# A change to a kernel

A Trainium2 kernel in raw Bass. Each change is traced through the code before it is run; then its result is given, and at the end why.

## The inputs

From the reference program:

~~~python
D_MODEL = 1024
BATCH = 1
SEQ = 256
DEPTH = 1
N_MIXERS = 2
RMS_EPS = 1e-5
SSD_EXPAND = 2
SSD_D_INNER = SSD_EXPAND * D_MODEL
SSD_HEADDIM = 64
SSD_N_HEADS = SSD_D_INNER // SSD_HEADDIM
SSD_N_GROUPS = 4
SSD_HEADS_PER_GROUP = SSD_N_HEADS // SSD_N_GROUPS
SSD_D_STATE = 128
SSD_D_CONV = 4
SSD_CHUNK = 128
SSD_GN = SSD_N_GROUPS * SSD_D_STATE
SSD_CONV_DIM = SSD_D_INNER + 2 * SSD_GN
SSD_IN_DIM = SSD_D_INNER + SSD_CONV_DIM + SSD_N_HEADS
DA_HEAD_DIM = 64
DA_N_HEADS = D_MODEL // (2 * DA_HEAD_DIM)
DA_Q_BLOCK = 128
MEM_LEN = 256
XA_N_HEADS = 4
XA_HEAD_DIM = D_MODEL // XA_N_HEADS
N_EXPERTS = 32
TOP_K = 4
D_FF = D_MODEL
SWIGLU_LIMIT = 7.0
SWIGLU_ALPHA = 1.702
MOE_BLOCK = 256
N_SSD_LAYERS = (DEPTH + N_MIXERS - 1) // N_MIXERS
N_DA_LAYERS = DEPTH // N_MIXERS
kernel_name = 'hybrid_ssd_diffattn_memxattn_moe'
~~~

The reference program's inputs, by name, type and shape:

~~~text
x: float32 [1, 256, 1024]
mem: float32 [1, 256, 1024]
mixer_norm: float32 [1, 1024]
xattn_norm: float32 [1, 1024]
mem_norm: float32 [1, 1024]
ffn_norm: float32 [1, 1024]
ssd_w_in: float32 [1, 1024, 5152]
ssd_conv_w: float32 [1, 4, 3072]
ssd_conv_b: float32 [1, 3072]
ssd_dt_bias: float32 [1, 32]
ssd_a_log: float32 [1, 32]
ssd_d: float32 [1, 32]
ssd_norm: float32 [1, 2048]
ssd_w_out: float32 [1, 2048, 1024]
da_w_qkv: float32 [0, 1024, 3072]
da_lambda_q1: float32 [0, 64]
da_lambda_k1: float32 [0, 64]
da_lambda_q2: float32 [0, 64]
da_lambda_k2: float32 [0, 64]
da_subln: float32 [0, 128]
da_w_o: float32 [0, 1024, 1024]
xa_w_q: float32 [1, 1024, 1024]
xa_w_kv: float32 [1, 1024, 2048]
xa_w_o: float32 [1, 1024, 1024]
moe_w_router: float32 [1, 1024, 32]
moe_b_router: float32 [1, 32]
moe_w_gate_up: float32 [1, 32, 1024, 2048]
moe_b_gate_up: float32 [1, 32, 2048]
moe_w_down: float32 [1, 32, 1024, 1024]
moe_b_down: float32 [1, 32, 1024]
final_norm: float32 [1024]
~~~

## The kernel

This version passes the check below. Parts that the changes do not touch are left out, as marked.

~~~python
from contextlib import ExitStack
import concourse.bass as bass
from concourse import mybir
F32 = mybir.dt.float32
F32R = mybir.dt.float32r
I32 = mybir.dt.int32
U32 = mybir.dt.uint32
ALU = mybir.AluOpType
ACT = mybir.ActivationFunctionType
AX_X = mybir.AxisListType.X
ds = bass.ds
P = 128
SEQ = 256
TC = SEQ // P
D = 1024
KD = D // P
DI = 2048
HEADS, HD, GROUPS, HPG = 32, 64, 4, 8
GW_ = DI // GROUPS
NCONV = 3072 // P
XH, XHD = 4, 256
NE, TOPK = 32, 4
SLOTS = 64
# ... lines 24 to 31 left out
WP = 4096
EP = 2048
GP, DP = 4, 2
RSLOTS = 8
MIDDLE = 8
HSLOTS = 4
def build(nc, x, mem, mixer_norm, xattn_norm, mem_norm, ffn_norm, w_in, conv_w, conv_b, dt_bias, a_log,
          d_skip, ssd_norm, w_out, xa_w_q, xa_w_kv, xa_w_o, w_router, b_router, w_gate_up, b_gate_up,
          w_down, b_down, final_norm, out):
    with ExitStack() as ctx:
        def sb(name, shape, dt=F32):
            return ctx.enter_context(nc.sbuf_tensor(name, shape, dt))
        def sem(name):
            return ctx.enter_context(nc.semaphore(name))
# ... lines 46 to 48 left out
        ring, ring_at = big("ring", (RSLOTS + HSLOTS) * EP)
        wring, wring_at = big("wring", 3 * WP)
        mid, mid_at = big("mid", HSLOTS * EP)
        hs, hs_at = big("hs", 4096)
        sq_at = hs_at + 4 * 2048
        def part(base, first, end, r=None, **sizes):
            v = base[:, first:end]
            return v.rearrange(r, **sizes) if r else v
        h = part(hs, 0, 2048, r="p (t n) -> p t n", t=TC)
        sq = part(hs, 2048, 4096)
# ... lines 59 to 70 stand in the diff
        yb = part(ring, 4096, 8192, r="p (t n) -> p t n", t=TC)
        xd = part(ring, 8192, 12288, r="p (t n) -> p t n", t=TC)
        uTh = part(uth, 0, 4096, r="p (k s) -> p k s", k=16)
# ... lines 74 to 81 stand in the diff
        btok = part(ring, 18432, 18944, r="p (g n) -> p g n", g=GROUPS)
        xde = part(ring, 18944, 19456)
# ... lines 84 to 96 stand in the diff
        eq = part(sq, 1024, 1280)
        lgT = part(sq, 1280, 1536)
        pr = part(ring, 6144, 8192, r="p (t h m) -> p t h m", t=TC, h=XH)
        prT = part(mid, 4096, 6144, r="p (h c s) -> p h c s", h=XH, c=2)
        wslot = [part(wring, WP * s, WP * (s + 1)) for s in range(3)]
        xs = part(wring, 0, 1024, r="p (m j s) -> p m j s", m=KD, j=2)
        act = part(wring, 1024, 1536, r="p (k s) -> p k s", k=KD)
# ... lines 104 to 106 left out
        sg = part(wring, 2304, 2816, r="p (j h s) -> p j h s", j=4, h=2)
        bdn = part(wring, 3072, 4096)
        g_fin = part(wring, 3072, 4096)
        xn = part(wring, 4096, 6144, r="p (t n) -> p t n", t=TC)
# ... lines 111 to 118 stand in the diff
        convw_c, convb_c, g_mix, g_xa, g_mem, g_ssd, g_rt = 0, 96, 120, 128, 136, 144, 160
        bguT = sb("bguT", [P, NE * 16])
        small = sb("small", [P, 3, HEADS])
        b_rt = sb("b_rt", [P, NE])
        eps = sb("eps", [P, 1])
        warm = sb("warm", [P, 1])
        nrm = sb("nrm", [P, 6, 2])
        rst = sb("rst", [P, 6, 2])
        dtv = sb("dtv", [P, TC, HEADS])
        dta = sb("dta", [P, TC, HEADS])
# ... lines 129 to 135 stand in the diff
        lg = sb("lg", [P, TC, NE])
        mx8 = sb("mx8", [P, TC, 8])
        ix8 = sb("ix8", [P, TC, 8], U32)
# ... lines 139 to 154 left out
        ps = [ctx.enter_context(nc.psum_tensor(f"ps{b}", [P, 512], F32)) for b in range(8)]
        (ld_x, ld_mem, ld_rows, ld_small, ld_bg, ld_g, ld_bdn, ld_wdt, ld_wrt, cst_step, cst_done) = (
            sem(n) for n in ("ld_x", "ld_mem", "ld_rows", "ld_small", "ld_bg", "ld_g", "ld_bdn", "ld_wdt",
                             "ld_wrt", "cst_step", "cst_done"))
        w_ready = [sem(f"w_ready{s}") for s in range(3)]
        g_ready = [sem(f"g_ready{s}") for s in range(2 * GP)]
        d_ready = [sem(f"d_ready{s}") for s in range(DP)]
        dl_ready = [sem(f"dl_ready{s}") for s in range(2 * DP)]
        (par_ps, par_sb, std, normed, nt_ps, nt_dve, nt_act, dt_ps, dt_e, dt_s, da_ok, ac_ps,
         u_ps, conv_done, silu_done, z_ps, z_done, xs_ps, xs_done, bt_ps, bt_sb, dec_in, dec_ok) = (
            sem(n) for n in ("par_ps", "par_sb", "std", "normed", "nt_ps", "nt_dve",
# ... lines 166 to 174 stand in the diff
            sem(n) for n in ("q_ps", "q_sb", "sc_ps", "nmax", "pexp", "pn_ok", "pT_ps", "pT_sb", "pv_ps",
                             "pv_sb"))
        (rt_ps, lmax, rexp, mask_ok, gate_ok, rank_ps, cnt_ps, val_ok, pos_ps, pick_ok, lst_ps, lst_ok) = (
            sem(n) for n in ("rt_ps", "lmax", "rexp", "mask_ok", "gate_ok", "rank_ps", "cnt_ps", "val_ok",
                             "pos_ps", "pick_ok", "lst_ps", "lst_ok"))
        fadd, ld_gf, wh_ok, wl_ok, xz_hi, oh_ok = (
            sem(n) for n in ("fadd", "ld_gf", "wh_ok", "wl_ok", "xz_hi", "oh_ok"))
        tap_ok = sem("tap_ok")
        dtT_ps, dtT_sb = sem("dtT_ps"), sem("dtT_sb")
        hT_ps, hT_act, hT_dve, wrt_ok, lgT_ok, lg_ps, mask4_ok, first_ps, first_xs = (
            sem(n) for n in ("hT_ps", "hT_act", "hT_dve", "wrt_ok", "lgT_ok", "lg_ps", "mask4_ok", "first_ps",
                             "first_xs"))
        sums_ok = sem("sums_ok")
        hot_first, gT_ps, gT_ok = sem("hot_first"), sem("gT_ps"), sem("gT_ok")
        (hot_ok, gath_a, gath_b, xsa_ok, xsb_ok, gu_used, gus_act, gus_dve, t_ps, gate_b, up_b, sg_ok, act_ok, dn_used, y_ok,
         scat_ok, st_ps, sT_ok, fin_ps, fsum, stdf, o_ok, ld_out) = (
            sem(n) for n in ("hot_ok", "gath_a", "gath_b", "xsa_ok", "xsb_ok", "gu_used", "gus_act", "gus_dve", "t_ps", "gate_b",
# ... lines 192 to 200 left out
        pieces += [cols(xa_w_kv, 0, 512 * 3)]
        pieces += [cols(xa_w_q, 0, 512 * n) for n in range(2)]
        pieces += [cols(xa_w_o, 0, 512 * n) for n in range(2)]
# ... lines 204 to 210 stand in the diff
            if n < KV_PIECE[0]:
                return z_ps, 2 * (n - W_Z) + 2
            if n in KV_PIECE:
                return kv_ps, 2 * KV_PIECE.index(n) + 2
# ... lines 215 to 228 stand in the diff
        def wloads(n):
            return n // 3 + 1 if n < W_O else (W_O // 3 + 2, W_O // 3 + 1)[n - W_O]
        def w_parts(n, k):
            base, slot = HI_AT[SPLIT.index(n)][k // 4]
            c0 = EP * slot + 512 * (k % 4)
            return base[:, c0:c0 + 512], wlo[:, WP * wslot_of(n) + 512 * k:WP * wslot_of(n) + 512 * (k + 1)]
        def w_half(n, half):
            base, slot = HI_AT[SPLIT.index(n)][half]
            c0 = WP * wslot_of(n) + EP * half
# ... lines 238 to 254 left out
        def load_gate_up(sp, e, odd, s):
            n = GP * odd + s
            sp.dma_start(gu_w(n), gu_dram[e, s, :, :, :]).then_inc(g_ready[n], 16)
# ... lines 258 to 261 left out
        def _(sp):
# ... lines 263 to 272 left out
            sp.dma_start(vb[:, :, :], mem.rearrange("(t p) d -> p t d", p=P)).then_inc(ld_mem, 16)
            for n, v in enumerate((dt_bias, a_log, d_skip)):
                sp.dma_start(small[:, n, :], v.partition_broadcast(P)).then_inc(ld_small, 16)
            sp.dma_start(b_rt[:, :], b_router.partition_broadcast(P)).then_inc(ld_small, 16)
            sp.dma_start(wrt[:, :, :], w_router.rearrange("(k p) n -> p k n", p=P)).then_inc(ld_wrt, 16)
# ... lines 278 to 298 stand in the diff
            load_gate_up(sp, 1, 1, 3)
            sp.dma_start(bdn[0:NE, :], b_down).then_inc(ld_bdn, 16)
            def reload_gate_up(e, i, c):
                for s in range(GP):
                    sp.wait_ge(gu_used, 2 * GP * i + (GP * (c - 2) + s + 1))
                    load_gate_up(sp, e, c % 2, s)
# ... lines 305 to 337 left out
        def _(pool):
# ... lines 339 to 361 left out
            pool.wait_ge(da_ok, 1)
            pool.wait_ge(z_ps, 8)
            for i in range(2 * GROUPS):
# ... lines 365 to 373 stand in the diff
            def take(n):
                pe.wait_ge(w_ready[wslot_of(n)], 16 * wloads(n))
                return wpiece(n)
# ... lines 377 to 380 left out
            def norm_transposes(n, src, bank0=0, filler=None):
                for t in range(TC):
                    pe.wait_ge(normed, 2 * n + t + 1)
                    for b in range(4):
# ... lines 385 to 387 left out
                        if t == TC - 1:
                            last.then_inc(nt_ps, 1)
                    if t == 0 and filler:
                        filler(t)
            def await_nt(n):
                pe.wait_ge(nt_dve, 4 * n + 4)
                pe.wait_ge(nt_act, 4 * n + 4)
# ... lines 395 to 413 left out
            def project_T(n, banks, src, done, guard):
                w = take(n)
                for b in range(2):
                    guard(b)
                    for m in range(2):
                        for k in range(KD):
                            c0 = (2 * b + m) * P
# ... lines 421 to 423 left out
            def split_tokens(n, t, bank, x_hl, k0=0, ks=range(KD), start=True, stop=True):
                xh, xl = x_hl
                for k in ks:
                    if k % 4 == 0:
                        pe.wait_ge(wl_ok, 2 * SPLIT.index(n) + k // 4 + 1)
                    wh, wl = w_parts(n, k)
# ... lines 430 to 434 left out
            def split_T(n, banks, x_hl, done, guard):
                for b in range(2):
                    guard(b)
                    for m in range(2):
                        for k in range(KD):
                            if k % 4 == 0:
                                pe.wait_ge(wl_ok, 2 * SPLIT.index(n) + k // 4 + 1)
                            wh, wl = w_parts(n, k)
                            c0, dst = (2 * b + m) * P, ps[banks[b]][:, SEQ * m:SEQ * (m + 1)]
# ... lines 444 to 453 left out
            def x_tokens(q):
                pe.wait_ge(silu_done, 2 * q + 6)
                for t in range(TC):
# ... lines 457 to 460 left out
                    last.then_inc(xs_ps, 1)
            for q in range(4):
                for half in range(2):
                    for t in range(TC):
# ... lines 465 to 470 left out
                        if half == 1:
                            last.then_inc(z_ps, 1)
# ... lines 473 to 481 left out
            for g in range(GROUPS):
                last = tr(ps[7][:, P * g:P * (g + 1)], bcT[:, g, 0:P], ident)
            last.then_inc(bt_ps, 1)
            pe.wait_ge(da_ok, 1)
            for c in range(TC):
                mm(ps[6][:, 32 * c:32 * c + 32], tri, dta[:, c, :], start=True, stop=True)
# ... lines 488 to 520 stand in the diff
                g, c = i // 2, i % 2
                pe.wait_ge(mt_ok, i + 1)
                if i:
                    pe.wait_ge(y_read, i)
                for j in range(HPG):
                    c0 = GW_ * g + HD * j
                    last = mm(ps[5][:, HD * j:HD * (j + 1)], mt[:, i % 2, j, :], xd[:, c, c0:c0 + HD],
                              start=True, stop=True)
                if c == 0:
                    pe.wait_ge(xde_ok, g + 1)
                    pe.wait_ge(bt_sb, 1)
                    if g == 0:
                        pe.wait_ge(dec_in, 1)
# ... lines 534 to 540 stand in the diff
            for i in range(2 * GROUPS):
                for _ in range(KV_FILL[i]):
                    keys_values(quarter)
                    quarter += 1
                if i + 1 < 2 * GROUPS:
                    prep(i + 1)
# ... lines 547 to 553 stand in the diff
                pe.wait_ge(un_ok, 2 * (j // 2) + 2)
                if j >= 4:
                    pe.wait_ge(ut_lo, j - 3)
                for k in (2 * j, 2 * j + 1):
                    for t in range(TC):
                        at_ = (k % 2) * SEQ + t * P
                        last = tr(ps[(j + 2) % 4][:, at_:at_ + P], yb[:, t, k * P:(k + 1) * P], ident)
                last.then_inc(ut_ps, 1)
            pe.wait_ge(y_read, 8)
            for kh in range(2):
                pe.wait_ge(ut_lo, 4 * kh + 4)
                for n, t in ((0, 0), (0, 1), (1, 0), (1, 1)) if kh == 0 else ((0, 0), (1, 0), (0, 1), (1, 1)):
                    last = split_tokens(W_OUT + 2 * kh + n, t, 4 + 2 * n + t, (uTh, uTl), k0=KD * kh,
                                        start=kh == 0, stop=kh == 1)
                    if t == 1 or kh == 1:
                        last.then_inc(wo_ps, 1)
            keys_values(12)
            keys_values(13)
            pe.wait_ge(kv_sb, 7)
# ... lines 573 to 576 left out
            for hd in range(XH):
                pe.wait_ge(q_sb, hd + 1)
# ... lines 579 to 585 left out
            for hd in range(XH):
                if hd == XH - 1:
                    pe.wait_ge(kv_sb, 8)
                pe.wait_ge(pn_ok, 2 * hd + 2)
                for mc in range(2):
                    for t in range(TC):
                        at_ = mc * SEQ + t * P
                        last = tr(ps[4 + hd][:, at_:at_ + P], pr[:, t, hd, P * mc:P * (mc + 1)], ident)
                last.then_inc(pT_ps, 1)
            for hd in range(XH):
                pe.wait_ge(pT_sb, hd + 1)
# ... lines 597 to 603 stand in the diff
            def ffn_transposes(t):
                for half in range(2):
                    pe.wait_ge(h_ok, 4 + 2 * t + half + 1)
                    for k in range(4 * half, 4 * half + 4):
                        last = tr(ps[2 * t + half][:, P * (k % 4):P * (k % 4 + 1)], h[:, t, P * k:P * (k + 1)], ident)
                    last.then_inc(hT_ps, 1)
            for n in range(2):
                for t in range(TC):
                    split_tokens(W_O + n, t, 4 + 2 * n + t, xo).then_inc(wo_ps, 1)
# ... lines 613 to 632 left out
            mm(ps[1][:, NE:2 * NE], ones, mask[:, 0, :], start=False, stop=True).then_inc(rank_ps, 1)
            G_BANK, D_BANK = 3, 2
            def first_gather(j):
                for half in range(2):
                    bank = ps[G_BANK if j else (D_BANK, G_BANK)[half]]
                    for m in range(4):
                        k = 4 * (m // 2) + 2 * half + m % 2
                        c0 = SLOTS * (4 * half * j + m)
# ... lines 641 to 663 left out
            def gate_up(i, c):
                first = isinstance(i, int) and 2 * i + c == 0
                for s in range(GP):
# ... lines 667 to 673 left out
                    for kk in range(2):
                        m = 4 * (s // 2) + 2 * kk + s % 2
                        for a in range(2):
                            for half in range(2):
                                c0 = 1024 * a + 512 * half
# ... lines 679 to 681 left out
            def transposes(i, c):
                pe.wait_ge(gus_act, 2 * i + (c + 1))
                pe.wait_ge(gus_dve, 2 * i + (c + 1))
                for a in range(2):
                    for j in range(4):
                        c0 = 512 * a + P * j
# ... lines 688 to 780 left out
        def _(act_):
            def fn(out_, in_, func, **kw):
                return nc.scalar.activation(out_, in_, func, **kw)
            act_.dma_start(rows_a[0:96, :], conv_w.rearrange("j (c p) -> (j c) p", p=P)).then_inc(ld_rows, 16)
            act_.dma_start(rows_a[96:120, :], conv_b.rearrange("(c p) -> c p", p=P)).then_inc(ld_rows, 16)
            for r0, v in ((0, mixer_norm), (8, xattn_norm)):
                act_.dma_start(rows_b[r0:r0 + KD, :], v.rearrange("(c p) -> c p", p=P)).then_inc(ld_rows, 16)
            def norm_stats(n, src, junk):
                for t in range(TC):
# ... lines 790 to 793 left out
                    fn(nrm[:, n, t:t + 1], nrm[:, n, t:t + 1], ACT.Sqrt, bias=eps[:, 0:1],
                       scale=1.0 / D).then_inc(std, 1)
# ... lines 796 to 798 left out
            def norm_out(n, dst, gains, bank0=0):
                for k in range(4, KD):
                    act_.wait_ge(nt_ps, 4 * n + k // 2 + 1)
                    src = ps[bank0 + k // 2][:, SEQ * (k % 2):SEQ * (k % 2 + 1)]
                    scale = 1.0 if gains is None else parT[:, gains + k:gains + k + 1]
                    fn(dst[:, k, :], src, ACT.Copy, scale=scale).then_inc(nt_act, 1)
            def w_hi(n, half):
                i = SPLIT.index(n)
                act_.wait_ge(w_ready[wslot_of(n)], 16 * wloads(n))
                if HI_FREE[i]:
                    signal, count = HI_FREE[i][half]
                    act_.wait_ge(signal, count)
                raw_, hi, _ = w_half(n, half)
                fn(hi, raw_, ACT.Copy).then_inc(wh_ok, 1)
# ... lines 813 to 818 left out
            act_.wait_ge(nt_dve, 4)
            act_.drain()
            fn(xz[0], xT[:, :, :], ACT.Copy).then_inc(xz_hi, 1)
            def tap(n):
                p, b = n // 2, n % 2
                c0 = (16 + 4 * p if p < 2 else 4 * (p - 2)) + 2 * b
                act_.wait_ge(u_ps, n + 1)
                if n >= 4:
                    act_.wait_ge(silu_done, n - 3)
                for m in range(2):
                    w = convw_c + 3 * NCONV + c0 + m
                    last = fn(cv[:, n % 4, m, :], ps[2 * (p % 2) + b][:, SEQ * m:SEQ * (m + 1)], ACT.Identity,
                              scale=parT[:, w:w + 1], bias=parT[:, convb_c + c0 + m:convb_c + c0 + m + 1])
                last.then_inc(tap_ok, 1)
            w_hi(1, 0)
            w_hi(1, 1)
            tap(0)
            w_hi(2, 0)
            w_hi(2, 1)
            tap(1)
            act_.wait_ge(ld_mem, 16)
# ... lines 840 to 846 stand in the diff
                if 2 <= n < 11:
                    tap(n + 1)
                if 2 <= n < 10:
                    w_hi(3 + (n - 2) // 2, n % 2)
                act_.wait_ge(conv_done, n + 1)
                p, b = n // 2, n % 2
                dst = bcT[:, 4 * p + 2 * b:4 * p + 2 * b + 2, :] if p < 2 else \
                    uT[:, 4 * (p - 2) + 2 * b:4 * (p - 2) + 2 * b + 2, :]
                fn(dst, cv[:, n % 4, :, :], ACT.Silu).then_inc(silu_done, 1)
# ... lines 856 to 868 stand in the diff
            act_.wait_ge(dec_in, 1)
            fn(dec[:, :, :], dec[:, :, :], ACT.Exp).then_inc(dec_ok, 1)
            def square_u(i):
                g, c = i // 2, i % 2
                u = slice(GW_ * g, GW_ * (g + 1))
                act_.wait_ge(u_ok, i + 1)
                fn(zs[:, c, u], yb[:, c, u], ACT.Square, accum_out=ssu[:, i:i + 1])
# ... lines 876 to 882 stand in the diff
                if i < 4:
                    fn(kT[:, 2 * i:2 * i + 2, :], src.rearrange("p (m s) -> p m s", m=2),
# ... lines 885 to 896 stand in the diff
            square_u(2 * GROUPS - 1)
            act_.drain()
            fn(rsu[:, :], ssu[:, :], ACT.Sqrt, bias=eps[:, 0:1], scale=1.0 / GW_).then_inc(stdu, 1)
            w_hi(W_OUT, 0)
            w_hi(W_OUT, 1)
            for half in range(sum(KV_FILL) // 2, 6):
                kv_out(half)
                if half == 4:
                    w_hi(W_OUT + 1, 0)
            for j in range(8):
                act_.wait_ge(ut_ps, j + 1)
                for k in (2 * j, 2 * j + 1):
                    last = fn(uTh[:, k, :], ps[(j + 2) % 4][:, SEQ * (k % 2):SEQ * (k % 2 + 1)], ACT.Copy,
                              scale=parT[:, g_ssd + k:g_ssd + k + 1])
                last.then_inc(ut_hi, 1)
            w_hi(W_OUT + 1, 1)
# ... lines 913 to 918 stand in the diff
            for b in range(4):
                act_.wait_ge(nt_ps, 8 + b + 1)
                for k in (2 * b, 2 * b + 1):
                    last = fn(xq[0][:, k, :], ps[b][:, SEQ * (k % 2):SEQ * (k % 2 + 1)], ACT.Copy,
                              scale=parT[:, g_xa + k:g_xa + k + 1])
                last.then_inc(nt_act, 1)
# ... lines 925 to 927 left out
            for b in range(4):
                act_.wait_ge(q_ps, b + 1)
                fn(qT[:, 2 * b:2 * b + 2, :], ps[4 + b][:, :].rearrange("p (m s) -> p m s", m=2), ACT.Copy,
                   scale=XHD ** -0.5).then_inc(q_sb, 1)
            for hd in range(XH):
                act_.wait_ge(nmax, hd + 1)
# ... lines 934 to 939 left out
            for hd in range(XH):
                act_.wait_ge(pv_ps, hd + 1)
                fn(xo[0][:, 2 * hd:2 * hd + 2, :], ps[hd][:, :].rearrange("p (m s) -> p m s", m=2),
                   ACT.Copy).then_inc(oh_ok, 1)
# ... lines 944 to 947 left out
            def first_out(j):
                for half in range(2):
# ... lines 950 to 953 left out
                    src = ps[3 if j else 2 + half][:, 256 * half * j:256 * half * j + 256]
                    fn(xs[:, 4 * half:4 * half + 4, j, :], src.rearrange("p (m c) -> p m c", m=4),
                       ACT.Copy).then_inc((xsa_ok, xsb_ok)[half] if j else first_xs, 1)
            def tokens_out(i, pair, half):
                act_.wait_ge((gath_a, gath_b)[half], i + (pair + half))
                fn(xs[:, 4 * half:4 * half + 4, :, :].rearrange("p m j c -> p (m j c)"), ps[3][:, :],
                   ACT.Copy).then_inc((xsa_ok, xsb_ok)[half], 1)
            def scatter_out(i, c):
                act_.wait_ge(st_ps, 2 * i + c)
                fn(scatT[:, :], ps[2][:, 0:SEQ], ACT.Copy).then_inc(sT_ok, 1)
            def gate_out(i, c):
                act_.wait_ge(gu_used, 2 * GP * i + GP * (c + 1))
                fn(gus[:, 0:512].rearrange("p (j q) -> p j q", j=4), ps[0][:, :].rearrange("p (q j) -> p j q", j=4),
                   ACT.Copy).then_inc(gus_act, 1)
            def sigmoid(i, c):
                act_.wait_ge(gate_b, 2 * i + (c + 1))
                fn(sg[:, :, :, :], gu[:, 0, :, :, :], ACT.Sigmoid, scale=ALPHA).then_inc(sg_ok, 1)
            def down_out(i, c):
                act_.wait_ge(dn_used, 2 * DP * i + DP * (c + 1))
                fn(ysb[:, :], ps[2][:, :], ACT.Copy).then_inc(y_ok, 1)
            def hT_out(t):
                act_.wait_ge(hT_ps, 2 * t + 1)
                fn(xr[:, 0:4, P * t:P * (t + 1)], ps[2 * t][:, :].rearrange("p (k s) -> p k s", k=4),
                   ACT.Copy).then_inc(hT_act, 1)
# ... lines 978 to 1035 left out
            for t in range(TC):
# ... lines 1037 to 1041 left out
                fn(rst[:, 4, t:t + 1], rst[:, 4, t:t + 1], ACT.Sqrt, bias=eps[:, 0:1],
                   scale=1.0 / D).then_inc(stdf, 1)
        @block.vector
        def _(dve):
# ... lines 1046 to 1065 left out
            def norm_out(n, dst, gains, bank0=0):
                for k in range(4):
                    dve.wait_ge(nt_ps, 4 * n + k // 2 + 1)
                    src = ps[bank0 + k // 2][:, SEQ * (k % 2):SEQ * (k % 2 + 1)]
                    if gains is None:
                        v.tensor_copy(dst[:, k, :], src).then_inc(nt_dve, 1)
                    else:
                        v.tensor_scalar(dst[:, k, :], src, parT[:, gains + k:gains + k + 1], None,
                                        ALU.mult).then_inc(nt_dve, 1)
            def w_lo(n, half):
                raw_, hi, lo_ = w_half(n, half)
                dve.wait_ge(wh_ok, 2 * SPLIT.index(n) + half + 1)
                v.tensor_tensor(lo_, raw_, hi.bitcast(F32), ALU.subtract).then_inc(wl_ok, 1)
# ... lines 1079 to 1085 left out
            def conv(n):
                p, b = n // 2, n % 2
                c0 = (16 + 4 * p if p < 2 else 4 * (p - 2)) + 2 * b
                dve.wait_ge(tap_ok, n + 1)
                for j in (2, 1, 0):
                    if j < 2:
                        dve.drain()
                    for m in range(2):
                        w = convw_c + j * NCONV + c0 + m
                        back = 3 - j
                        src = ps[2 * (p % 2) + b][:, SEQ * m:SEQ * (m + 1) - back]
# ... lines 1097 to 1105 left out
            v.tensor_copy(dtT, ps[6][:, 0:SEQ]).then_inc(dtT_sb, 1)
# ... lines 1107 to 1116 left out
            v.tensor_tensor(dta[:, :, :], dta[:, :, :], dtv[:, :, :], ALU.subtract).then_inc(dt_e, 1)
# ... lines 1118 to 1127 left out
            for n in (15, 13, 11, 9, 7, 5, 3):
                dve.drain()
                v.scalar_tensor_tensor(out=acm[:, :, :], in0=acm[:, :, :], scalar=1.0 / n, in1=dtb_[:, :, :],
                                       op0=ALU.add, op1=ALU.mult)
            dve.drain()
            v.scalar_tensor_tensor(out=dta[:, :, :], in0=acm[:, :, :], scalar=1.0, in1=dta[:, :, :],
                                   op0=ALU.add, op1=ALU.mult)
            dve.drain()
            v.scalar_tensor_tensor(out=dtv[:, :, :], in0=dta[:, :, :], scalar=2.0, in1=dtv[:, :, :],
# ... lines 1137 to 1145 stand in the diff
            for n in range(3, 12):
                if n == 8:
                    for t in range(TC):
                        norm_chunk(1, t, vb, vb)
                if 3 <= n < 11:
                    w_lo(3 + (n - 3) // 2, (n - 3) % 2)
# ... lines 1152 to 1158 stand in the diff
                return ap.unsqueeze(2).to_broadcast([P, HPG, HD])
            for n in range(8):
                q, t = n // 2, n % 2
                hs, cs = slice(HPG * q, HPG * (q + 1)), slice(GW_ * q, GW_ * (q + 1))
                if q < 2:
                    w_lo(W_Z + q + 2, t)
                dve.wait_ge(xs_ps, n + 1)
# ... lines 1166 to 1185 stand in the diff
                gs, hs = slice(GW_ * g, GW_ * (g + 1)), slice(HPG * g, HPG * (g + 1))
                if c == 0:
                    dve.wait_ge(dec_ok, 1)
                    v.tensor_tensor(by_head(xde), by_head(xd[:, 0, gs]), spread(dec[:, 0, hs]),
                                    ALU.mult).then_inc(xde_ok, 1)
                dve.wait_ge(exp_ok, i + 1)
                v.tensor_tensor(mt[:, i % 2, :, :], mt[:, i % 2, :, :],
# ... lines 1193 to 1198 stand in the diff
                v.tensor_tensor(yb[:, c, gs], yb[:, c, gs], ps[5][:, :], ALU.add).then_inc(y_read, 1)
                if c == 1:
                    dve.drain()
                    v.tensor_tensor(yb[:, c, gs], yb[:, c, gs], ytmp, ALU.add)
                dve.drain()
                v.tensor_tensor(yb[:, c, gs], yb[:, c, gs], zs[:, c, gs], ALU.mult).then_inc(u_ok, 1)
# ... lines 1205 to 1207 left out
            for i in range(2 * GROUPS):
                g, c = i // 2, i % 2
                gs = slice(GW_ * g, GW_ * (g + 1))
                v.tensor_scalar(yb[:, c, gs], yb[:, c, gs], rsu[:, i:i + 1], None, ALU.mult).then_inc(un_ok, 1)
# ... lines 1212 to 1221 left out
            w_lo(W_OUT + 1, 1)
            for n in (2, 3):
                w_lo(W_OUT + n, 0)
                w_lo(W_OUT + n, 1)
            def add_out(first, t, step=1):
                for n in range(2):
# ... lines 1228 to 1233 stand in the diff
            w_lo(W_Q, 0)
            for b in range(4):
                dve.wait_ge(nt_act, 8 + b + 1)
                for k in (2 * b, 2 * b + 1):
                    last = v.scalar_tensor_tensor(out=xq[1][:, k, :], scalar=parT[:, g_xa + k:g_xa + k + 1],
                                                  in0=ps[b][:, SEQ * (k % 2):SEQ * (k % 2 + 1)],
                                                  in1=xq[0][:, k, :].bitcast(F32), op0=ALU.mult, op1=ALU.subtract)
                last.then_inc(nt_dve, 1)
# ... lines 1242 to 1244 left out
            for hd in range(XH):
                dve.wait_ge(sc_ps, hd + 1)
                v.tensor_reduce(att[:, 0, 2 * hd:2 * hd + 2], ps[hd][:, :].rearrange("p (t m) -> p t m", t=TC),
                                AX_X, ALU.max, negate=True).then_inc(nmax, 1)
            for hd in range(XH):
                dve.wait_ge(pexp, hd + 1)
                v.reciprocal(att[:, 2, 2 * hd:2 * hd + 2], att[:, 1, 2 * hd:2 * hd + 2])
                dve.drain()
                for t in range(TC):
                    n = 2 * hd + t
                    v.tensor_scalar(pr[:, t, hd, :], pr[:, t, hd, :], att[:, 2, n:n + 1], None,
                                    ALU.mult).then_inc(pn_ok, 1)
            for hd in range(XH):
                dve.wait_ge(pT_ps, hd + 1)
                v.tensor_copy(prT[:, hd, :, :], ps[4 + hd][:, :].rearrange("p (c s) -> p c s", c=2)).then_inc(pT_sb, 1)
            for hd in range(XH):
                dve.wait_ge(oh_ok, hd + 1)
                dst = slice(2 * hd, 2 * hd + 2)
                v.tensor_tensor(xo[1][:, dst, :], ps[hd][:, :].rearrange("p (m s) -> p m s", m=2),
                                xo[0][:, dst, :].bitcast(F32), ALU.subtract).then_inc(pv_sb, 1)
# ... lines 1265 to 1269 left out
            v.tensor_tensor(wrt[:, :, :], wrt[:, :, :], parT[:, g_rt:g_rt + KD].unsqueeze(2).to_broadcast([P, KD, NE]),
                            ALU.mult).then_inc(wrt_ok, 1)
# ... lines 1272 to 1439 left out
~~~

## The check

Each version is built for the chip and then run in the instruction-level simulator with its race detector on. The run must end, and the outputs must be finite and agree with the reference within bounds. A version can fail by a data race, a semaphore race, a deadlock, NaN or inf, wrong values, a read of memory that it has not written, or a refusal by the build. The simulator fills memory that was never written with NaN and refuses most reads of bytes that still belong to an earlier tile.

## Change 1, to the kernel above

~~~diff
--- before.py
+++ after.py
@@ -59,12 +59,12 @@
         lo_ring = nc.alloc_sbuf_tensor_at("lo_ring", [P, HSLOTS * EP], F32R, offset=ring_at + 4 * RSLOTS * EP)
         hi_ring = nc.alloc_sbuf_tensor_at("hi_ring", [P, HSLOTS * EP], F32R, offset=mid_at)
         wlo = nc.alloc_sbuf_tensor_at("wlo", [P, 3 * WP], F32R, offset=wring_at)
-        act_lo = nc.alloc_sbuf_tensor_at("act_lo", [P, 6144], F32R, offset=ring_at)
+        act_lo = nc.alloc_sbuf_tensor_at("act_lo", [P, 12288], F32R, offset=ring_at)
         uth = nc.alloc_sbuf_tensor_at("uth", [P, 4096], F32R, offset=ring_at + 4 * 12288)
         sq_lo = nc.alloc_sbuf_tensor_at("sq_lo", [P, 2048], F32R, offset=sq_at)
         xT = part(mid, 0, 2048, r="p (k s) -> p k s", k=KD)
         xr = part(wring, 6144, 8192, r="p (k s) -> p k s", k=KD)
-        memT = part(mid, 2048, 4096, r="p (k s) -> p k s", k=KD)
+        vv = part(mid, 0, 2048, r="p (t n) -> p t n", t=TC)
         kT = part(mid, 4096, 6144, r="p (k s) -> p k s", k=KD)
         vb = part(mid, 6144, 8192, r="p (t n) -> p t n", t=TC)
         zs = part(ring, 0, 4096, r="p (t n) -> p t n", t=TC)
@@ -74,8 +74,9 @@
         uTl = part(act_lo, 0, 4096, r="p (k s) -> p k s", k=16)
         x3 = "p (k s) -> p k s"
         xz = part(hi_ring, 4096, 6144, r=x3, k=KD), part(sq_lo, 0, 2048, r=x3, k=KD)
-        xq = part(hi_ring, 0, 2048, r=x3, k=KD), part(act_lo, 4096, 6144, r=x3, k=KD)
-        xo = part(hi_ring, 0, 2048, r=x3, k=KD), part(hi_ring, 2048, 4096, r=x3, k=KD)
+        mem_hl = part(hi_ring, 2048, 4096, r=x3, k=KD), part(hi_ring, 6144, 8192, r=x3, k=KD)
+        xq = part(act_lo, 0, 2048, r=x3, k=KD), part(act_lo, 4096, 6144, r=x3, k=KD)
+        xo = part(hi_ring, 6144, 8192, r=x3, k=KD), part(hi_ring, 4096, 6144, r=x3, k=KD)
         uT = part(ring, 12288, 16384, r="p (k s) -> p k s", k=16)
         bcT = part(ring, 16384, 18432, r="p (k s) -> p k s", k=8)
         cv = part(ring, 18432, 20480, r="p (b m s) -> p b m s", b=4, m=2)
@@ -84,13 +85,13 @@
         ytmp = part(ring, 19456, 19968)
         cbm = part(ring, 19968, 20224, r="p (b l) -> p b l", b=2)
         mt = part(ring, 20480, 22528, r="p (b h l) -> p b h l", b=2, h=HPG)
-        du = part(ring, 22528, 24576, r="p (b h l) -> p b h l", b=2, h=HPG)
+        du_hl = (part(lo_ring, 6144, 8192, r="p (b h l) -> p b h l", b=2, h=HPG),
+                 part(hi_ring, 0, 2048, r="p (b h l) -> p b h l", b=2, h=HPG))
         dtT = part(ring, 16384, 16640)
         rows_a = part(ring, 20480, 20608)
         rows_b = part(ring, 20608, 20736)
         bg_rows = part(ring, 10240, 10752)
         xn0 = part(ring, 4096, 6144, r="p (t n) -> p t n", t=TC)
-        states = part(sq, 0, 2048, r="p (g n) -> p g n", g=GROUPS)
         xn2 = part(sq, 0, 2048, r="p (t n) -> p t n", t=TC)
         qT = part(sq, 0, 2048, r="p (k s) -> p k s", k=KD)
         g_ffn = part(sq, 0, D)
@@ -111,8 +112,11 @@
         gus = part(wring, 6144, 7168)
         gu = part(wring, 7168, 8192, r="p (a j h s) -> p a j h s", a=2, j=4, h=2)
         ysb = sb("ysb", [P, 512])
+        state = ysb
         cst = sb("cst", [P, 4, P])
         ident, tri, stri, ones = (cst[:, n, :] for n in range(4))
+        low = part(lo_ring, 3840, 3968)
+        ah = sb("ah", [P, TC, HEADS], F32R)
         wdt = sb("wdt", [P, KD, HEADS])
         wrt = sb("wrt", [P, KD, NE])
         parT = sb("parT", [P, 168])
@@ -129,7 +133,7 @@
         dtb_ = sb("dtb_", [P, TC, HEADS])
         acm = sb("acm", [P, TC, HEADS])
         dec = sb("dec", [P, 2, HEADS])
-        aneg = sb("aneg", [P, HEADS])
+        aneg = part(ring, 10752, 10784)
         ssu = sb("ssu", [P, 8])
         rsu = sb("rsu", [P, 8])
         att = sb("att", [P, 3, 8])
@@ -166,9 +170,9 @@
                              "nt_act", "dt_ps", "dt_e", "dt_s", "da_ok", "ac_ps", "u_ps", "conv_done",
                              "silu_done", "z_ps", "z_done", "xs_ps", "xs_done", "bt_ps", "bt_sb", "dec_in",
                              "dec_ok"))
-        (du_ok, prep_ps, diff_ok, cb_ok, exp_ok, mt_ok, main_ps, st_ok, xde_ok, y_read, u_ok, ssu_ok, kv_ps,
+        (du_ok, prep_ps, cb_ok, exp_ok, mt_ok, main_ps, st_ok, xde_ok, y_read, u_ok, ssu_ok, kv_ps,
          kv_sb, stdu, un_ok, ut_ps, ut_hi, ut_lo, wo_ps, h_ok) = (
-            sem(n) for n in ("du_ok", "prep_ps", "diff_ok", "cb_ok", "exp_ok", "mt_ok", "main_ps", "st_ok",
+            sem(n) for n in ("du_ok", "prep_ps", "cb_ok", "exp_ok", "mt_ok", "main_ps", "st_ok",
                              "xde_ok", "y_read", "u_ok", "ssu_ok", "kv_ps", "kv_sb", "stdu", "un_ok", "ut_ps",
                              "ut_hi", "ut_lo", "wo_ps", "h_ok"))
         (q_ps, q_sb, sc_ps, nmax, pexp, pn_ok, pT_ps, pT_sb, pv_ps, pv_sb) = (
@@ -204,7 +208,9 @@
         W_U, W_Z, W_OUT, W_Q, W_O = 0, 6, 13, 18, 20
         KV_PIECE = (10, 11, 12, 17)
         KV_BANK = (0, 1, 0, 1, 0, 1, 0, 7)
-        KV_FILL = (2, 1, 1, 1, 1, 1, 1, 1)
+        KV_FILL = (2, 2, 0, 2, 1, 1, 1, 1)
+        KV_SPLIT = {0: ((11, 0),), 1: ((11, 1),), 2: ((12, 0),), 5: ((12, 1),)}
+        KV_SPLIT = tuple(KV_SPLIT[i] if i in KV_SPLIT else () for i in range(2 * GROUPS))
         def used(n):
             if n < W_Z:
                 return u_ps, 2 * (n - W_U) + 2
@@ -215,14 +221,18 @@
             if n < W_Q:
                 return wo_ps, (1, 2, 5, 6)[n - W_OUT]
             return (q_ps, 2 * (n - W_Q) + 2) if n < W_O else (wo_ps, 9 + n - W_O)
-        SPLIT = (1, 2, 3, 4, 5, 6, 7, 8, 9, 13, 14, 15, 16, 18, 19, 20, 21)
+        SPLIT = tuple(range(1, 22))
         even, odd = ((lo_ring, 2), (lo_ring, 3)), ((lo_ring, 1), (hi_ring, 0))
         over_zs = (act_lo, 0), (act_lo, 1)
         late_ = ((lo_ring, 0), (lo_ring, 1)), ((lo_ring, 2), (lo_ring, 3))
         early = (uth, 0), (uth, 1)
-        HI_AT = (early, even, over_zs, even, over_zs) + (even, odd, even, odd) + 4 * late_
-        HI_FREE = ((), (), (), ((u_ps, 6),) * 2, ((u_ps, 8),) * 2, ((u_ps, 10),) * 2, (), ((z_ps, 1), (z_ps, 2)), ((z_ps, 3), (z_ps, 4)), (), (),
-                   ((wo_ps, 1),) * 2, ((wo_ps, 2),) * 2, ((wo_ps, 5),) * 2, ((wo_ps, 6),) * 2,
+        kv_hi = (((uth, 0), (sq_lo, 0)), ((uth, 1), (uth, 0)), ((sq_lo, 0), (uth, 1)))
+        over_xd = (act_lo, 4), (act_lo, 5)
+        HI_AT = ((early, even, over_zs, even, over_zs) + (even, odd, even, odd) + kv_hi + 2 * late_ + (over_xd,) +
+                 2 * late_)
+        HI_FREE = ((), (), (), ((u_ps, 6),) * 2, ((u_ps, 8),) * 2, ((u_ps, 10),) * 2, (), ((z_ps, 1), (z_ps, 2)), ((z_ps, 3), (z_ps, 4)),
+                   ((xs_ps, 4), (z_ps, 8)), ((xs_ps, 8), (kv_ps, 2)), ((kv_ps, 2), (kv_ps, 4)), (), (),
+                   ((wo_ps, 1),) * 2, ((wo_ps, 2),) * 2, ((main_ps, 8),) * 2, ((wo_ps, 5),) * 2, ((wo_ps, 6),) * 2,
                    ((q_ps, 2),) * 2, ((q_ps, 4),) * 2)
         def wslot_of(n):
             return n % 3 if n < W_O else 2 * (n - W_O)
@@ -278,21 +288,24 @@
             for n in range(3, len(pieces)):
                 if n == W_O:
                     sp.wait_ge(wo_ps, 6)
-                    for s in (2, 3, 0):
-                        load_gate_up(sp, 0, 0, s)
+                    load_gate_up(sp, 0, 0, 3)
+                if n == W_O + 1:
+                    sp.wait_ge(q_ps, 4)
+                    load_gate_up(sp, 0, 0, 0)
                 signal, count = used(n - 3 if n < W_O else (W_Q, KV_PIECE[3])[n - W_O])
                 sp.wait_ge(signal, count)
                 sp.dma_start(wpiece(n), pieces[n]).then_inc(w_ready[wslot_of(n)], 16)
+            load_gate_up(sp, 0, 0, 2)
             sp.wait_ge(sc_ps, XH)
             sp.dma_start(g_ffn, ffn_norm.partition_broadcast(P)).then_inc(ld_g, 16)
             sp.wait_ge(pT_ps, XH)
             load_gate_up(sp, 0, 0, 1)
             sp.wait_ge(pv_ps, XH)
-            load_gate_up(sp, 1, 1, 1)
+            load_gate_up(sp, 1, 1, 0)
             for s in range(DP):
                 sp.wait_ge(wo_ps, 8 + 2 * s)
                 load_down(sp, 0, s)
-            load_gate_up(sp, 1, 1, 0)
+            load_gate_up(sp, 1, 1, 1)
             load_gate_up(sp, 1, 1, 2)
             sp.wait_ge(hot_first, 1)
             sp.wait_ge(sums_ok, 1)
@@ -365,9 +378,10 @@
                 g, c = i // 2, i % 2
                 if i >= 2:
                     pool.wait_ge(prep_ps, i - 1)
-                a = dta[:, c, HPG * g:HPG * (g + 1)]
-                nc.gpsimd.tensor_tensor(du[:, i % 2, :, :], tri.unsqueeze(1).to_broadcast([P, HPG, P]),
-                                        a.unsqueeze(2).to_broadcast([P, HPG, P]), ALU.mult).then_inc(du_ok, 1)
+                for part_, a in zip(du_hl, (ah.bitcast(F32), dtb_)):
+                    nc.gpsimd.tensor_tensor(part_[:, i % 2, :, :], tri.unsqueeze(1).to_broadcast([P, HPG, P]),
+                                            a[:, c, HPG * g:HPG * (g + 1)].unsqueeze(2).to_broadcast([P, HPG, P]),
+                                            ALU.mult).then_inc(du_ok, 1)
         @block.tensor
         def _(pe):
             mm, tr = nc.tensor.matmul, nc.tensor.transpose
@@ -488,33 +502,45 @@
             mm(ps[6][:, 64:96], ones, dta[:, 0, :], start=True, stop=True).then_inc(ac_ps, 1)
             def prep(i):
                 g, c = i // 2, i % 2
-                pe.wait_ge(du_ok, i + 1)
+                pe.wait_ge(du_ok, 2 * i + 2)
                 if i:
-                    pe.wait_ge(diff_ok, i)
+                    pe.wait_ge(exp_ok, i)
                     pe.wait_ge(cb_ok, i)
                 else:
                     pe.wait_ge(z_done, 8)
                     pe.wait_ge(xs_done, 8)
                 for b in range(2):
-                    mm(ps[2 + b][:, :], ones, du[:, i % 2, 4 * b:4 * b + 4, :], start=True, stop=True)
+                    for n in range(2):
+                        mm(ps[2 + b][:, :], low, du_hl[n][:, i % 2, 4 * b:4 * b + 4, :], start=n == 0,
+                           stop=n == 1)
                 mm(ps[4][:, 0:P], bcT[:, g, P * c:P * (c + 1)], bcT[:, 4 + g, P * c:P * (c + 1)],
                    start=True, stop=True).then_inc(prep_ps, 1)
             def keys_values(quarter):
                 i, half = quarter // 2, quarter // 2 % 2
-                w = take(KV_PIECE[i // 2])
+                n = KV_PIECE[i // 2]
+                mh, ml = mem_hl
                 bank = ps[KV_BANK[i]]
                 if 2 <= i < 6 and quarter % 2 == 0:
                     pe.wait_ge(kv_sb, i - 1)
                 if i < 4:
                     m = quarter % 2
+                    dst, c0 = bank[:, SEQ * m:SEQ * (m + 1)], (2 * half + m) * P
                     for k in range(KD):
-                        c0 = (2 * half + m) * P
-                        last = mm(bank[:, SEQ * m:SEQ * (m + 1)], w[:, k, c0:c0 + P], memT[:, k, :],
-                                  start=k == 0, stop=k == KD - 1)
+                        if k % 4 == 0:
+                            pe.wait_ge(wl_ok, 2 * SPLIT.index(n) + k // 4 + 1)
+                        wh, wl = w_parts(n, k)
+                        mm(dst, wh[:, c0:c0 + P], mh[:, k, :], start=k == 0, stop=False)
+                        mm(dst, wh[:, c0:c0 + P], ml[:, k, :], start=False, stop=False)
+                        last = mm(dst, wl[:, c0:c0 + P], mh[:, k, :], start=False, stop=k == KD - 1)
                 else:
+                    rows = slice(P * half, P * (half + 1))
                     for k in range(4 * (quarter % 2), 4 * (quarter % 2) + 4):
-                        last = mm(bank[:, :], memT[:, k, P * half:P * (half + 1)], w[:, k, :],
-                                  start=k == 0, stop=k == KD - 1)
+                        if k % 4 == 0:
+                            pe.wait_ge(wl_ok, 2 * SPLIT.index(n) + k // 4 + 1)
+                        wh, wl = w_parts(n, k)
+                        mm(bank[:, :], mh[:, k, rows], wh, start=k == 0, stop=False)
+                        mm(bank[:, :], mh[:, k, rows], wl, start=False, stop=False)
+                        last = mm(bank[:, :], ml[:, k, rows], wh, start=False, stop=k == KD - 1)
                 if quarter % 2:
                     last.then_inc(kv_ps, 1)
             def scan(i):
@@ -534,7 +560,7 @@
                     mm(ps[6][:, :], btok[:, g, :], xde, start=True, stop=True).then_inc(main_ps, 1)
                 else:
                     pe.wait_ge(st_ok, g + 1)
-                    mm(ps[6][:, :], bcT[:, 4 + g, P:2 * P], states[:, g, :], start=True,
+                    mm(ps[6][:, :], bcT[:, 4 + g, P:2 * P], state[:, :], start=True,
                        stop=True).then_inc(main_ps, 1)
             prep(0)
             quarter = 0
@@ -547,7 +573,7 @@
                 scan(i)
             for quarter in range(quarter, 12):
                 keys_values(quarter)
-            pe.wait_ge(diff_ok, 8)
+            pe.wait_ge(exp_ok, 8)
             for j in range(8):
                 if j == 2:
                     pe.wait_ge(kv_sb, 6)
@@ -597,7 +623,7 @@
                 for dv in range(2):
                     for mc in range(2):
                         c0 = XHD * hd + P * dv
-                        last = mm(ps[hd][:, SEQ * dv:SEQ * (dv + 1)], vb[:, mc, c0:c0 + P], prT[:, hd, mc, :],
+                        last = mm(ps[hd][:, SEQ * dv:SEQ * (dv + 1)], vv[:, mc, c0:c0 + P], prT[:, hd, mc, :],
                                   start=mc == 0, stop=mc == 1)
                 last.then_inc(pv_ps, 1)
             pe.wait_ge(pv_sb, XH)
@@ -840,7 +866,7 @@
             norm_stats(1, vb, part(ring, 8192, 10240, r="p (t n) -> p t n", t=TC))
             tap(2)
             act_.wait_ge(ld_small, 64)
-            fn(aneg[:, :], small[:, 1, :], ACT.Exp)
+            fn(aneg, small[:, 1, :], ACT.Exp)
             act_.wait_ge(dt_e, 1)
             fn(dta[:, :, :], dta[:, :, :], ACT.Exp).then_inc(dt_s, 1)
             for n in range(12):
@@ -856,13 +882,21 @@
             act_.drain()
             w_hi(W_Z + 1, 0)
             w_hi(W_Z + 1, 1)
-            norm_out(1, memT, g_mem, 4)
+            for b in range(4):
+                act_.wait_ge(nt_ps, 4 + b + 1)
+                for k in (2 * b, 2 * b + 1):
+                    last = fn(mem_hl[0][:, k, :], ps[4 + b][:, SEQ * (k % 2):SEQ * (k % 2 + 1)], ACT.Copy,
+                              scale=parT[:, g_mem + k:g_mem + k + 1])
+                last.then_inc(nt_act, 1)
             for n in range(8):
                 q, t = n // 2, n % 2
                 act_.wait_ge(z_ps, n + 1)
                 fn(zs[:, t, 512 * q:512 * (q + 1)], ps[2 * (q % 2) + t][:, :], ACT.Silu).then_inc(z_done, 1)
                 if q < 2:
                     w_hi(W_Z + q + 2, t)
+                elif n == 5:
+                    w_hi(KV_PIECE[0], 0)
+            w_hi(KV_PIECE[0], 1)
             act_.wait_ge(bt_ps, 1)
             act_.drain()
             fn(btok, ps[7][:, :].rearrange("p (g n) -> p g n", g=GROUPS), ACT.Copy).then_inc(bt_sb, 1)
@@ -876,7 +910,7 @@
             def state_out(i):
                 if i % 2 == 0:
                     act_.wait_ge(main_ps, i + 1)
-                    fn(states[:, i // 2, :], ps[6][:, :], ACT.Copy).then_inc(st_ok, 1)
+                    fn(state[:, :], ps[6][:, :], ACT.Copy).then_inc(st_ok, 1)
             def kv_out(i):
                 act_.wait_ge(kv_ps, i + 1)
                 src = ps[KV_BANK[i]][:, :]
@@ -885,12 +919,18 @@
                        ACT.Copy).then_inc(kv_sb, 1)
                 else:
                     n = (i - 4) // 2
-                    fn(vb[:, i % 2, 512 * n:512 * (n + 1)], src, ACT.Copy).then_inc(kv_sb, 1)
+                    fn(vv[:, i % 2, 512 * n:512 * (n + 1)], src, ACT.Copy).then_inc(kv_sb, 1)
             for i in range(2 * GROUPS):
-                act_.wait_ge(diff_ok, i + 1)
-                fn(mt[:, i % 2, :, :], mt[:, i % 2, :, :], ACT.Exp).then_inc(exp_ok, 1)
+                act_.wait_ge(prep_ps, i + 1)
+                if i >= 2:
+                    act_.wait_ge(main_ps, i - 1)
+                for b in range(2):
+                    last = fn(mt[:, i % 2, 4 * b:4 * b + 4, :], ps[2 + b][:, :].rearrange("p (h l) -> p h l", h=4), ACT.Exp)
+                last.then_inc(exp_ok, 1)
                 for half in range(sum(KV_FILL[:i]) // 2, sum(KV_FILL[:i + 1]) // 2):
                     kv_out(half)
+                for n, half in KV_SPLIT[i]:
+                    w_hi(n, half)
                 if i:
                     state_out(i - 1)
                     square_u(i - 1)
@@ -913,6 +953,8 @@
             for n in (2, 3):
                 w_hi(W_OUT + n, 0)
                 w_hi(W_OUT + n, 1)
+            w_hi(KV_PIECE[3], 0)
+            w_hi(KV_PIECE[3], 1)
             norm_stats(2, h, xn2)
             w_hi(W_Q, 0)
             kv_out(6)
@@ -1137,9 +1179,12 @@
                                    op0=ALU.mult, op1=ALU.add)
             dve.drain()
             for t in range(TC):
-                last = v.scalar_tensor_tensor(out=dta[:, t, :], in0=dtv[:, t, :], scalar=-1.0, in1=aneg[:, :],
+                v.scalar_tensor_tensor(out=dta[:, t, :], in0=dtv[:, t, :], scalar=-1.0, in1=aneg,
                                               op0=ALU.mult, op1=ALU.mult)
-            last.then_inc(da_ok, 1)
+            dve.drain()
+            v.tensor_copy(ah[:, :, :], dta[:, :, :])
+            dve.drain()
+            v.tensor_tensor(dtb_[:, :, :], dta[:, :, :], ah.bitcast(F32)[:, :, :], ALU.subtract).then_inc(da_ok, 1)
             dve.wait_ge(par_ps, 2)
             v.tensor_copy(bguT[:, :].rearrange("p (r j) -> p j r", j=4),
                           ps[5][:, :].rearrange("p (j r) -> p j r", j=4)).then_inc(par_sb, 1)
@@ -1152,7 +1197,13 @@
                 conv(n)
             w_lo(W_Z + 1, 0)
             w_lo(W_Z + 1, 1)
-            norm_out(1, memT, g_mem, 4)
+            for b in range(4):
+                dve.wait_ge(nt_act, 4 + b + 1)
+                for k in (2 * b, 2 * b + 1):
+                    last = v.scalar_tensor_tensor(out=mem_hl[1][:, k, :], scalar=parT[:, g_mem + k:g_mem + k + 1],
+                                                  in0=ps[4 + b][:, SEQ * (k % 2):SEQ * (k % 2 + 1)],
+                                                  in1=mem_hl[0][:, k, :].bitcast(F32), op0=ALU.mult, op1=ALU.subtract)
+                last.then_inc(nt_dve, 1)
             def by_head(ap):
                 return ap.rearrange("p (j d) -> p j d", d=HD)
             def spread(ap):
@@ -1166,20 +1217,20 @@
                 v.tensor_tensor(by_head(xd[:, t, cs]), by_head(ps[4 + t][:, :]), spread(dtv[:, t, hs]), ALU.mult)
                 v.tensor_tensor(by_head(yb[:, t, cs]), by_head(ps[4 + t][:, :]), spread(small[:, 2, hs]),
                                 ALU.mult).then_inc(xs_done, 1)
+                if n == 5:
+                    w_lo(KV_PIECE[0], 0)
+                if n == 6:
+                    v.tensor_scalar(low, tri, -1.0, 1.0, ALU.mult, ALU.add)
             dve.wait_ge(ac_ps, 1)
             v.tensor_copy(acm[:, :, :], ps[6][:, 0:64].rearrange("p (t n) -> p t n", t=TC))
             dve.drain()
             v.tensor_copy(dec[:, 1, :], acm[:, 1, :])
             v.tensor_tensor(dec[:, 0, :], ps[6][:, 64:96], acm[:, 0, :], ALU.subtract).then_inc(dec_in, 1)
+            w_lo(KV_PIECE[0], 1)
             def decays(i):
                 g, c = i // 2, i % 2
                 dve.wait_ge(prep_ps, i + 1)
                 v.tensor_tensor(cbm[:, i % 2, :], ps[4][:, 0:P], tri, ALU.mult).then_inc(cb_ok, 1)
-                for j in range(HPG):
-                    hcol = HPG * g + j
-                    last = v.tensor_scalar(mt[:, i % 2, j, :], ps[2 + j // 4][:, P * (j % 4):P * (j % 4 + 1)],
-                                           acm[:, c, hcol:hcol + 1], 0.0, ALU.subtract, ALU.min)
-                last.then_inc(diff_ok, 1)
             decays(0)
             for i in range(2 * GROUPS):
                 g, c = i // 2, i % 2
@@ -1193,6 +1244,8 @@
                                 cbm[:, i % 2, :].unsqueeze(1).to_broadcast([P, HPG, P]), ALU.mult).then_inc(mt_ok, 1)
                 if i + 1 < 2 * GROUPS:
                     decays(i + 1)
+                for n, half in KV_SPLIT[i]:
+                    w_lo(n, half)
                 dve.wait_ge(main_ps, i + 1)
                 if c == 1:
                     v.tensor_tensor(by_head(ytmp), by_head(ps[6][:, :]), spread(dec[:, 1, hs]), ALU.mult)
@@ -1228,6 +1281,8 @@
                     dve.wait_ge(wo_ps, first + (2 * t + n if step == 1 else t + step * n))
                     r = h[:, t, 512 * n:512 * (n + 1)]
                     v.tensor_tensor(r, r, ps[4 + 2 * n + t][:, :], ALU.add).then_inc(h_ok, 1)
+            w_lo(KV_PIECE[3], 0)
+            w_lo(KV_PIECE[3], 1)
             for t in range(TC):
                 add_out(3, t)
                 norm_chunk(2, t, xn2, h)
~~~

### Trace

1. Inventory, in diff order.
   - Aliases: `act_lo` grows to 12288 floats. `vv` takes mid 0..2048, `mem_hl` takes mid 2048..4096 and 6144..8192. `xq[0]` moves to ring 0..2048, `xo` to mid 6144..8192 and 4096..6144.
   - `du_hl` is at ring 22528..24576 and mid 0..2048. `states` becomes `state = ysb`. `low` is at ring 20224..20352. `ah` is new. `aneg` is at ring 10752..10784.
   - `diff_ok` is removed. `KV_FILL` becomes (2,2,0,2,1,1,1,1), with a new `KV_SPLIT`. `SPLIT` grows to pieces 1..21, with new `HI_AT` and `HI_FREE`.
   - SP reorders the gate/up loads. Pool makes two products per trip. PE `prep` and `keys_values` go to split form. `pv` reads `vv`.
   - ACT: new `mem_hl[0]`, exp read straight from PSUM, extra `w_hi` calls, one state tile. DVE: `ah`/`dtb_`, `mem_hl[1]`, `low`, extra `w_lo` calls, `diff` removed.

2. Table lengths. `SPLIT` has 21 entries. `HI_AT` has 5+4+3+4+1+4 = 21. `HI_FREE` has 9+3+4+1+4 = 21. For piece n the index is n-1, so piece 13 (`W_OUT`) has index 12 and piece 14 index 13. The tables agree.

3. Does `mem_hl[1]` overwrite `vb` while PE transposes it? Both lie in mid 6144..8192. DVE writes k=0,1 (`vb` t=0, first half) after `nt_act` 5, which follows `nt_ps` 5. That increment comes only at t=1, after every t=0 transpose. The last write, b=3, covers t=1 columns 512..1024 after the last transpose. Ordered.

4. Does `vv` collide with `du_hl[1]`? `kv_out(4)` writes mid 0..512 at i=7, after `act_.wait_ge(prep_ps, i + 1)` = 8. `kv_out(5)` comes later still. All du reads have ended by then.

5. Does `xo[1]` collide with `prT`? Both give head hd the floats 4096+512·hd onward. DVE writes after `oh_ok` hd+1, itself after `pv_ps` hd+1, when that head's `prT` has been read. `xo[0]` covers `mem_hl[1]` and the retired `vb`, and `pv` now reads `vv`. Clean.

6. Highs of the KV pieces. Piece 10 half 0 covers uT k=0..7 and waits `xs_ps` 4, which is x_tokens 0 and 1. Half 1 covers `xz[1]` and waits `z_ps` 8. Piece 11 waits `xs_ps` 8, then `kv_ps` 2; piece 12 waits `kv_ps` 2, then 4. Quarters 0..3 fall in trips 0 and 1, so `kv_ps` 2 is available at i=1. Quarters 6 and 7 fall in i=4 and i=5, so `kv_ps` 4 is available at i=5, where (12,1) is converted, and quarter 8 comes at i=6. No cycle there. Piece 17 covers xd after `main_ps` 8.

7. The decay matrix. `low` is 1-tri, and the product with tri·a sums a over m<s≤l: the wanted difference on and above the diagonal, zero below it, so exp gives 1 there and `cbm` masks it. `low` is issued before the eighth `xs_done`, which `prep(0)` awaits. Whether PE still reads piece 9's high in lo_ring slot 1 when `low` is written depends on left-out lines.

8. `aneg` in xd's place: ACT writes it before its `dt_s` increment, DVE reads it for `dta` and drains before xd is written on the same queue. `state`: `state_out(2g+2)` waits `main_ps` 2g+3, which follows the read of group g.

9. What else depends on `KV_FILL`? ACT runs, after the scan loop and unchanged, `for half in range(sum(KV_FILL) // 2, 6): kv_out(half)` with `if half == 4: w_hi(W_OUT + 1, 0)`. The old sum is 2+7 = 9, so the range is 4, 5 and `w_hi(14, 0)` is issued. The new sum is 2+2+0+2+1+1+1+1 = 10, so the range is only 5.
   Inside the loop the halves are i=0: 0; i=1: 1; i=3: 2; i=5: 3; i=7: range(9//2, 10//2) = 4. `kv_out(4)` thus moved into the loop, where no `w_hi` hangs on it. `half == 4` is never true, and no printed line issues `w_hi(W_OUT + 1, 0)` elsewhere: `KV_SPLIT` names only pieces 11 and 12, and `w_hi(W_OUT + 1, 1)` is the other half.

10. Counting `wh_ok`. Each `w_hi` adds 1 in SPLIT order. After `w_hi(13, 1)` the count is 26. DVE's `w_lo(14, 0)` waits `2 * SPLIT.index(n) + half + 1` = 2·13+0+1 = 27. ACT's next increment is `w_hi(14, 1)`, after its `ut_ps` loop. The position of `w_lo(14, 0)` lies in left-out lines 1212 to 1221, so both cases are followed.

11. Case one: it stands before the `ut_lo` work on DVE. DVE waits for 27. PE at j=4 waits `ut_lo` 1, so `ut_ps` 5 never comes. ACT stays at j=4 of its loop and never reaches `w_hi(14, 1)`. DVE, PE and ACT wait on one another for ever.

12. Case two: it stands after that work. `w_hi(14, 1)` supplies 27 and `w_lo(14, 0)` would read a high that was never made (lo_ring slot 2 holds old mt, bytes of an earlier tile, which the simulator refuses to read). By the count alone, every later `w_lo` now needs the next `w_hi`: `w_lo(14, 1)` takes 28 from `w_hi(15, 0)`, and so on to `w_lo(16, 1)`, which takes 32 from `w_hi(17, 0)`. Then `w_lo(17, 1)` waits 34. ACT has made 33 after `w_hi(17, 1)`, and its next is `w_hi(W_Q, 0)`, behind `norm_stats(2, h, xn2)`. That needs the residual h, whose `add_out(3, t)` DVE issues only after `w_lo(KV_PIECE[3], 1)`.
    The body of `norm_stats` is left out. Even if it did not wait, the totals decide: 41 increments are made, and `w_lo(21, 1)` needs 42.

13. Remaining loads. Slot 0 (ring 0..4096, by the printed alias pattern) is loaded after `q_ps` 4, when `xq[0]` has been read. Slot 2 follows the `kv_ps` 8 wait of piece 21, so piece 17's high is spent. Slot placement itself is left out. New names all have writers; `ah.bitcast(F32)` is read by Pool in SBUF, legal, and the exp reads PSUM on ACT, which the Trainium skill's PSUM page allows.

14. Weighing. The lost `w_hi(W_OUT + 1, 0)` leaves `wh_ok` one short on every schedule, so the run should stop with DVE, PE and ACT waiting. Stale values in piece 14 would be read only in case two, where the simulator refuses bytes of an earlier tile. A race on `low` is merely possible. The forecast is a hang.

Verdict before the run: it deadlocks (chance of passing: 4 in 100).

### Result

The version failed with a data race.

~~~text
RaceCondition: Single-core race (core 0)
READ(ring) without proper synchronization with prior op WRITE(ring) which is DVE instruction #162, but this READ is only synchronized with DVE instructions through #160.
Prior Instruction I-4326 : DVE TensorTensor wait:S[prep_ps]>=1 out=[dt.float32@ring_set+19968:[[24576, 128], [1, 128]]] in=[dt.float32@ps4_set:[[512, 128], [1, 128]], dt.float32@cst_set+128:[[512, 128], [1, 128]]] op=AluOpType.mult  update:S[cb_ok]++1
Current Instruction I-4330 : DVE TensorTensor wait:S[exp_ok]>=1 out=[dt.float32@ring_set+20480:[[24576, 128], [1, 1024]]] in=[dt.float32@ring_set+20480:[[24576, 128], [1, 1024]], dt.float32@ring_set+19968:[[24576, 128], [0, 8], [1, 128]]] op=AluOpType.mult  update:S[mt_ok]++1
~~~

## Trying a fix

The message sets two DVE instructions against each other: #162 is `decays(0)` writing `cbm` at ring 19968, and the mask product of trip 0 reads it back after `exp_ok` 1, ordered only through #160. Before the change ACT's exp waited for `diff_ok`, which DVE raised after `cbm`. The change's `act_.wait_ge(prep_ps, i + 1)` bypasses DVE, so `exp_ok` no longer proves that write. Later trips have the `dve.drain()` before the `zs` product; trip 0 has none. The read needs `cb_ok` i + 1, raised by exactly this write, so the wait belongs there. A second loss of order from the change, found in steps 9 and 10, is mended too: with `KV_FILL` summing to 10, `half == 4` never occurs after the loop, so `w_hi(W_OUT + 1, 0)` must follow `kv_out(5)`.

~~~diff
--- before.py
+++ after.py
@@ -942,5 +942,5 @@
             for half in range(sum(KV_FILL) // 2, 6):
                 kv_out(half)
-                if half == 4:
+                if half == 5:
                     w_hi(W_OUT + 1, 0)
             for j in range(8):
@@ -1240,4 +1240,5 @@
                     v.tensor_tensor(by_head(xde), by_head(xd[:, 0, gs]), spread(dec[:, 0, hs]),
                                     ALU.mult).then_inc(xde_ok, 1)
+                dve.wait_ge(cb_ok, i + 1)
                 dve.wait_ge(exp_ok, i + 1)
                 v.tensor_tensor(mt[:, i % 2, :, :], mt[:, i % 2, :, :],
~~~

`cb_ok` is exactly i + 1 at the read, since `decays(i + 1)` comes later on DVE, so the new wait covers the mask without a cycle. The moved `w_hi` restores `wh_ok` 27 and the total of 42; `kv_out(5)` before it needs only quarter 11, whose lows were made by trip 5. The main risk is a further race that this one hid, in the left-out slot placement, the gate and up loads, or `low` over piece 9's high. Chance of passing: 77 in 100.

The patched version passed the check.

The run confirms both hunks together, not on a chip; neither was tested alone, so the hang stays unproven. The `cb_ok` wait cures the race; from trip 1 on it repeats an order that a drain already gives. Nothing of the change is given up. A `dve.drain()` at the same place would also serve. The cause says `w_hi(W_OUT + 1, 0)` "must follow `kv_out(5)`"; any place on ACT after `w_hi(W_OUT, 1)` and before the `ut_ps` loop serves. A place after that loop keeps the count too, but it would leave the cycle of step 11 if DVE's `w_lo(W_OUT + 1, 0)` stands before the `ut_lo` work, and its place is in left-out lines. "Left-out slot placement" in the forecast was a guess.

## Why change 1 failed

An engine's own queue does not order its read after its write; a wait that covers the write, directly or through a later instruction of that engine or another engine's semaphore, or a drain, has to stand between them. The check applies this rule, and the Trainium skill's VectorE page says for the chip that DRAIN does not make a same-engine read-after-write safe. Before the change the subtractions raised `diff_ok` after the `cbm` write, and in-order completion likely carried the order on to `exp_ok`.

The second fault has a rule of its own: `w_lo` waits for a count taken from `SPLIT`, so each `w_hi` has to be issued once and in that order, however `KV_FILL` divides the quarters.

On a chip: the VectorE page says DRAIN does not make a same-engine read-after-write safe without a semaphore, yet lists one intervening DVE op among the things that removed the staleness it measured. At i=0 `xde` intervenes; at later trips other DVE work does. Whether a chip run would read stale bytes is therefore unclear, not run.

The trace in hindsight. No step visited the `cbm` read. Step 7 said only "`cbm` masks it", and step 1 listed "`diff` removed" without following the orderings that went with it. The diff and the kernel listing together print both halves: ACT's `act_.wait_ge(diff_ok, i + 1)` becomes `act_.wait_ge(prep_ps, i + 1)`, while DVE still reads `cbm` after `exp_ok`. Asking which wait now covers that write would have shown none at i=0.

Steps 9 to 12 found a real missing `w_hi(W_OUT + 1, 0)`; the patched version restores it. By the count it is a second fault, met later than the race. Its hang was not run. The counts 26, 27, 41 and 42 stand, and so do the fill sum of 10 and step 6's "Quarters 0..3 fall in trips 0 and 1".

Step 14 ranked the hang first, though the race lies in the first scan trip, before any `w_lo(W_OUT + 1, 0)`.

To carry over. When a change deletes a semaphore or moves an engine's wait to an earlier producer, list every write that the old chain covered, same-engine DVE reads included, and find the wait that covers each now.
